# A change to a kernel

A Trainium2 kernel in Tile for eight cores. Each change is traced through the code before it is run; then its result is given, and at the end why.

## The inputs

From the reference program:

~~~python
D_MODEL = 1024
BATCH = 1
SEQ = 512
DEPTH = 1
CHUNK = 64
D_CONV = 1024
CONV_WIDTH = 3
HEAD_DIM = 64
N_HEADS = 16
D_ATT = N_HEADS * HEAD_DIM
Q_BLOCK = 128
N_GROUPS = 4
EXPERTS_PER_GROUP = 8
N_EXPERTS = N_GROUPS * EXPERTS_PER_GROUP
TOP_K = 2
D_EXPERT = 512
MOE_BLOCK = 256
EPS = 1e-6
SPLITS = (D_CONV, D_CONV, D_CONV, D_ATT, D_ATT, D_ATT, N_HEADS, D_MODEL, D_MODEL)
D_IN_PROJ = sum(SPLITS)
kernel_name = "hybrid_conv_fox_hiermoe_block"
_drawn_inputs = setup_float32
def setup_float32(seed: int = 0) -> dict:
    key = jax.random.key(0)
    ks = jax.random.split(key, 20)
    f32 = jnp.float32
    nrm = lambda k, shape, fan: jax.random.normal(k, shape, f32) * (fan ** -0.5)
    return {
        "x": jax.random.normal(ks[0], (BATCH, SEQ, D_MODEL), f32),
        "norm_mix_g": 1.0 + 0.02 * jax.random.normal(ks[1], (D_MODEL,), f32),
        "w_in": nrm(ks[2], (D_MODEL, D_IN_PROJ), D_MODEL),
        "conv_w": nrm(ks[3], (CONV_WIDTH, D_CONV), CONV_WIDTH),
        "conv_b": 0.01 * jax.random.normal(ks[4], (D_CONV,), f32),
        "b_forget": jax.random.uniform(ks[5], (N_HEADS,), f32, 1.0, 6.0),
        "w_conv_out": nrm(ks[6], (D_CONV, D_MODEL), D_CONV),
        "w_att_out": nrm(ks[7], (D_ATT, D_MODEL), D_ATT),
        "w_out": nrm(ks[8], (D_MODEL, D_MODEL), D_MODEL),
        "norm_ffn_g": 1.0 + 0.02 * jax.random.normal(ks[9], (D_MODEL,), f32),
        "w_router_group": nrm(ks[10], (D_MODEL, N_GROUPS), D_MODEL),
        "w_router_expert": nrm(ks[11], (N_GROUPS, D_MODEL, EXPERTS_PER_GROUP), D_MODEL),
        "w_e_gate": nrm(ks[12], (N_EXPERTS, D_MODEL, D_EXPERT), D_MODEL),
        "w_e_up": nrm(ks[13], (N_EXPERTS, D_MODEL, D_EXPERT), D_MODEL),
        "w_e_down": nrm(ks[14], (N_EXPERTS, D_EXPERT, D_MODEL), D_EXPERT),
        "norm_final_g": 1.0 + 0.02 * jax.random.normal(ks[15], (D_MODEL,), f32),
    }
def setup_float32(seed=0):
    import zlib
    import numpy as np
    out = dict(_drawn_inputs(seed))
    spreads = {}
    factors = {'conv_b': 4.929, 'norm_final_g': 2.864}
    for name, (base, spread) in spreads.items():
        noise = np.random.default_rng([zlib.crc32(name.encode()), seed]).standard_normal(out[name].shape)
        drawn = base * np.exp(spread * noise) if base else spread * noise
        out[name] = __import__('jax').numpy.asarray(drawn.astype(out[name].dtype))
    for name, factor in factors.items():
        out[name] = (out[name] * factor).astype(out[name].dtype)
    return out
def setup_inputs():
    return {k: jnp.asarray(v).astype(jnp.bfloat16) for k, v in setup_float32(0).items()}
~~~

## The kernel

This version passes the check below.

~~~python
import concourse.bass as bass
from concourse import mybir
from concourse.kernels.custom_comms.mesh import (
    tile_mesh_allgather_device,
    tile_mesh_alltoall_device,
)
from concourse.replica_groups import get_cc_xor_peer_info
from concourse.kernels.custom_comms.operand import DstId, remote_transfer
ALL = ("core_a", "core_b", "hbm")
G8 = [list(range(8))]
BF = mybir.dt.bfloat16
F32 = mybir.dt.float32
ALU = mybir.AluOpType
ACT = mybir.ActivationFunctionType
AX = mybir.AxisListType
S = 512
D = 1024
EPS = 1e-6
C = 64
COL = {"cb": 0, "cc": 1024, "cu": 2048, "q": 3072, "k": 4096, "v": 5120, "f": 6144, "gc": 6160, "ga": 7184}
def input_shard_spec():
    return {
        "conv_w": (None, ALL),
        "conv_b": (ALL,),
        "b_forget": (ALL,),
    }
def kernel(tc, ins, outs):
    nc = tc.nc
    V, A, P, T, Y = nc.vector, nc.scalar, nc.gpsimd, nc.tensor, nc.sync
    pid = nc.sync.partition_id()
    x = ins["x"]
    w_in = ins["w_in"]
    from contextlib import ExitStack
    ctx = ExitStack()
    cst = ctx.enter_context(tc.sbuf_pool(name="cst", bufs=1))
    ps = ctx.enter_context(tc.psum_pool(name="ps", bufs=1))
    turn = [0]
    def mm_tile(shape, dt=F32, tag=None, bufs=None):
        if tag is None:
            turn[0] = (turn[0] + 1) % 5
            tag, bufs = ("mm", 3) if turn[0] < 3 else ("pj", 2)
        return ps.tile(shape, dt, tag=tag, bufs=bufs, name=tag)
    wg = [cst.tile([128, 8, 512], BF, name=f"wg{e}") for e in range(4)]
    wu = [cst.tile([128, 8, 512], BF, name=f"wu{e}") for e in range(4)]
    w_co = cst.tile([128, 8, 512], BF, name="w_co")
    w_ao = cst.tile([128, 8, 512], BF, name="w_ao")
    w_o = cst.tile([128, 4, 1024], BF, name="w_o")
    wd = [cst.tile([128, 4, 1024], BF, name=f"wd{e}")[:] for e in range(2)]
    wd += [w[:].rearrange("p (a b) c -> p a (b c)", b=2) for w in (w_ao, w_co)]
    r1 = cst.tile([128, 8, 128], BF, name="r1")
    rg = cst.tile([128, 4, 256], BF, name="rg")
    r2 = cst.tile([128, 8, 128], BF, name="r2")
    xrcv = cst.tile([128, 512], BF, name="xrcv")
    x_own = cst.tile([128, 512], BF, name="x_own")
    g2b = cst.tile([128, 512], BF, name="g2b")
    gfb = cst.tile([128, 512], BF, name="gfb")
    wrg = cst.tile([128, 2, 4, 4], BF, name="wrg")
    wre = cst.tile([128, 4, 2, 4, 8], BF, name="wre")
    wr = cst.tile([128, 2, 4, 36], BF, name="wr")
    x1 = cst.tile([128, 512], F32, name="x1")
    h2all = cst.tile([128, 8, 512], BF, name="h2all")
    wl = cst.tile([128, 8, 4], BF, name="wl")
    zer = cst.tile([128, 512], BF, name="zer")
    bfg = cst.tile([128, 2], BF, name="bfg")
    P.dma_start(out=bfg[:], in_=ins["b_forget"][:].partition_broadcast(128))
    gv = cst.tile([1, 2, D], BF, name="gv")
    P.dma_start(out=gv[:, 0, :], in_=ins["norm_ffn_g"][:].unsqueeze(0))
    P.dma_start(out=gv[:, 1, :], in_=ins["norm_final_g"][:].unsqueeze(0))
    ident = cst.tile([128, 128], BF, name="ident")
    cmask = cst.tile([128, 128], BF, name="cmask")
    pm = cst.tile([128, 128], F32, name="pm")
    utri = cst.tile([64, 2, 64], BF, name="utri")
    ones = cst.tile([128, 128], BF, name="ones")
    iota = cst.tile([128, 64, 4], BF, name="iota")
    utriF = cst.tile([128, 128], F32, name="utriF")
    onesF = cst.tile([128, 128], F32, name="onesF")
    V.memset(zer[:], 0.0)
    def warm(n, after=None):
        with ExitStack() as es:
            if after is not None:
                es.enter_context(tc.issue_after(after.ins))
            wt = mm_tile([128, 512])
            for _ in range(n):
                T.matmul(wt[:], lhsT=zer[:, 0:128], rhs=zer[:], start=True, stop=True)
    P.memset(ident[:], 0.0)
    P.affine_select(out=ident[:], in_=ident[:], compare_op=ALU.not_equal, fill=1.0, base=0, pattern=[[-1, 128]], channel_multiplier=1)
    P.memset(cmask[:], 0.0)
    P.affine_select(out=cmask[:], in_=cmask[:], compare_op=ALU.is_ge, fill=-1e30, base=0, pattern=[[-1, 128]], channel_multiplier=1)
    V.memset(ones[:], 1.0)
    P.affine_select(out=utri[:], in_=ones[0:64, :].rearrange("p (a b) -> p a b", a=2), compare_op=ALU.is_gt, fill=0.0, base=0, pattern=[[0, 2], [1, 64]], channel_multiplier=-1)
    P.iota(iota[:], pattern=[[1, 64], [0, 4]], base=1, channel_multiplier=0, allow_small_or_imprecise_dtypes=True)
    V.memset(onesF[:], 1.0)
    P.affine_select(out=utriF[:], in_=onesF[:], compare_op=ALU.is_ge, fill=0.0, base=0, pattern=[[1, 128]], channel_multiplier=-1)
    identh = cst.tile([128, 128], BF, name="identh")
    P.tensor_scalar(out=identh[:], in0=ident[:], scalar1=0.5, scalar2=None, op0=ALU.mult)
    slot = cst.tile([128, 1], F32, name="slot")
    for h in range(2):
        P.iota(slot[h * 64 : h * 64 + 64, :], pattern=[[0, 1]], base=1, channel_multiplier=1, allow_small_or_imprecise_dtypes=True)
    epst = cst.tile([128, 1], F32, name="epst")
    V.memset(epst[:], EPS)
    for h in range(2):
        P.tensor_tensor(out=pm[:, h * 64 : h * 64 + 64], in0=ident[:, 0:64], in1=ident[:, 64:128], op=ALU.add)
    p1c = ExitStack()
    p1 = p1c.enter_context(tc.sbuf_pool(name="p1", bufs=1))
    pre = p1.tile([128, 4, 2], F32, name="pre")
    V.memset(pre[:, 0, :], 0.0)
    asm = p1.tile([128, 4, 2, 67], BF, name="asm")
    V.memset(asm[:], 0.0)
    A.preload_act_table_set("natural_log_exp_and_others")
    xs = []
    for j in range(4):
        t = p1.tile([128, D], BF, name=f"xs{j}")
        Y.dma_start(out=t[:], in_=x[0, j * 128 : (j + 1) * 128, :])
        xs.append(t)
    rows = p1.tile([12, 128], BF, name="rows")
    A.dma_start(out=rows[0:8, :], in_=ins["norm_mix_g"][:].rearrange("(k p) -> k p", p=128))
    A.dma_start(out=rows[8:11, :], in_=ins["conv_w"][:, :])
    A.dma_start(out=rows[11:12, :], in_=ins["conv_b"][:].unsqueeze(0))
    P.dma_start(out=wrg[:], in_=ins["w_router_group"][:, :].rearrange("(h p c) n -> p h c n", h=2, c=4))
    for g in range(4):
        P.dma_start(out=wre[:, g, :, :, :], in_=ins["w_router_expert"][g].rearrange("(h p c) n -> p h c n", h=2, c=4))
    P.tensor_copy(out=wr[:, :, :, 0:4], in_=wrg[:])
    for g in range(4):
        P.tensor_copy(out=wr[:, :, :, 4 + 8 * g : 12 + 8 * g], in_=wre[:, g, :, :, :])
    wv = p1.tile([128, 8, 130], BF, name="wv")
    def wslice(name, n=128):
        return w_in[:, bass.ds(pid * n + COL[name], n)].rearrange("(k p) c -> p k c", p=128)
    def small_loads():
        for h in range(2):
            hs = slice(h * 64, (h + 1) * 64)
            hc = slice(h * 512, (h + 1) * 512)
            Y.dma_start(out=x_own[hs, :], in_=x[0, bass.ds(pid * 64, 64), hc])
    Y.dma_start(out=wv[:, :, 0:128], in_=wslice("v"))
    Y.dma_start(out=wv[:, :, 128:130], in_=wslice("f", 2))
    wb = {}
    for nm in ["q", "k", "cc", "cu", "cb"]:
        wb[nm] = p1.tile([128, 8, 128], BF, name=f"w_{nm}")
        Y.dma_start(out=wb[nm][:], in_=wslice(nm))
    wgt = p1.tile([128, 8, 256], BF, name="wgt")
    Y.dma_start(out=wgt[:], in_=w_in[:, bass.ds(pid * 64 + (pid % 4) * 448 + COL["gc"], 256)].rearrange("(k p) c -> p k c", p=128))
    for i in range(2):
        wb[f"g{i}"] = wgt[:, :, i * 128 : i * 128 + 128]
    small_loads()
    half = (pid % 2) * 512
    chunks = []
    def mine(nm, e):
        return ins[nm][bass.ds(pid * 4 + e, 1), :, :].squeeze(0)
    def add_w(t, src, kt, step):
        v = src.rearrange("(k p) c -> p k c", p=128)
        for k in range(0, kt, step):
            chunks.append((t[:, k : k + step, :], v[:, k : k + step, :]))
    add_w(w_ao, ins["w_att_out"][:, bass.ds(half, 512)], 8, 2)
    add_w(w_co, ins["w_conv_out"][:, bass.ds(half, 512)], 8, 2)
    add_w(w_o, ins["w_out"][bass.ds(half, 512), :], 4, 1)
    for e in range(4):
        add_w(wg[e], mine("w_e_gate", e), 8, 2)
        add_w(wu[e], mine("w_e_up", e), 8, 2)
    for nh in range(2):
        for e in range(4):
            for h in range(2):
                cs = slice(h * 512 + nh * 256, h * 512 + nh * 256 + 256)
                chunks.append((wd[e][:, :, cs], mine("w_e_down", e)[:, cs].rearrange("(k p) c -> p k c", p=128)))
    paced = []
    def sync_dep(d, on):
        tc.add_manual_dep(
            d.ins,
            on.ins.name,
            mybir.DependencyInfo(mybir.DependencyClass.Sync, mybir.DependencyReason.DATA),
            reason="pace",
        )
    def feed(n, *gates):
        for i in range(n):
            if not chunks:
                return
            o, src = chunks.pop(0)
            d = Y.dma_start(out=o, in_=src)
            if len(paced) >= 4:
                sync_dep(d, paced[-4])
            for g in gates:
                sync_dep(d, g)
            paced.append(d)
    feed(21)
    warm(8)
    rp = mm_tile([128, 12], BF, tag="sm", bufs=1)
    lrp = T.transpose(rp[:], rows[:], ident[0:12, 0:12])
    colf = p1.tile([128, 12], F32, name="colf")
    V.tensor_copy(out=colf[:], in_=rp[:])
    cwf = colf[:, 8:12]
    warm(2, lrp)
    def spread(i, out, after):
        with tc.issue_after(after.ins):
            gp = mm_tile([128, 512])
            for h in range(2):
                T.matmul(gp[h * 64 : h * 64 + 64, :], lhsT=ones[0:1, 0:64], rhs=gv[:, i, h * 512 : h * 512 + 512], start=True, stop=True)
        A.copy(out=out[:], in_=gp[:])
    v_sb = p1.tile([128, 4, 128], BF, name="v_sb")
    f_sb = p1.tile([128, 4, 2], F32, name="f_sb")
    def vf(j):
        vp = mm_tile([128, 130])
        for k in range(8):
            T.matmul(vp[:], lhsT=xT[:, k, j * 128 : (j + 1) * 128], rhs=wv[:, k, :], start=(k == 0), stop=(k == 7))
        A.copy(out=v_sb[:, j, :], in_=vp[:, 0:128])
        V.tensor_tensor(out=f_sb[:, j, :], in0=vp[:, 128:130], in1=bfg[:], op=ALU.add)
    xT = p1.tile([128, 8, S], BF, name="xT")
    for j in range(4):
        sq = p1.tile([128, D], BF, tag="sq", bufs=2, name="sq")
        st = p1.tile([128, 3], F32, tag="st", bufs=4, name="st")
        if j == 1:
            V.scalar_tensor_tensor(out=sq[:], in0=xs[j][:], scalar=1.0, in1=xs[j][:], op0=ALU.mult, op1=ALU.mult, accum_out=st[:, 0:1])
        else:
            A.activation(out=sq[:], in_=xs[j][:], func=ACT.Square, accum_out=st[:, 0:1])
        A.activation(out=st[:, 1:2], in_=st[:, 0:1], func=ACT.Ln, scale=1.0 / D, bias=epst[:, 0:1])
        A.activation(out=st[:, 2:3], in_=st[:, 1:2], func=ACT.Exp, scale=-0.5)
        xn = p1.tile([128, D], BF, tag="xn", bufs=2, name="xn")
        V.tensor_scalar(out=xn[:], in0=xs[j][:], scalar1=st[:, 2:3], scalar2=None, op0=ALU.mult)
        tp = mm_tile([128, 8, 128], BF, tag="tp", bufs=2)
        for k in range(8):
            ltr = T.transpose(tp[:, k, :], xn[:, k * 128 : (k + 1) * 128], ident[:])
        js = slice(j * 128, (j + 1) * 128)
        V.tensor_tensor(out=xT[:, 0:5, js], in0=tp[:, 0:5, :], in1=colf[:, 0:5].unsqueeze(2).to_broadcast([128, 5, 128]), op=ALU.mult)
        for k in range(5, 8):
            A.activation(out=xT[:, k, js], in_=tp[:, k, :], func=ACT.Copy, scale=colf[:, k : k + 1])
        if j < 2:
            warm(3, ltr)
        if j >= 2:
            vf(j - 2)
    vf(2)
    vf(3)
    lastp = [None]
    def proj(nm):
        pt = mm_tile([128, 512], tag="pj", bufs=2)
        for hf in range(2):
            for k in range(8):
                lastp[0] = T.matmul(pt[:, hf * 256 : hf * 256 + 256], lhsT=wb[nm][:, k, :], rhs=xT[:, k, hf * 256 : hf * 256 + 256], start=(k == 0), stop=(k == 7))
        return pt
    qa = p1.tile([67, 2, 512], BF, name="qa")
    ka = p1.tile([67, 2, 512], BF, name="ka")
    V.memset(qa[64:67, :, :], 1.0)
    qp = proj("q")
    lq = lastp[0]
    A.copy(out=qa[0:64, 0, :], in_=qp[0:64, :])
    A.copy(out=qa[0:64, 1, :], in_=qp[64:128, :])
    lf = p1.tile([128, 4, 2], F32, name="lf")
    A.activation(out=lf[:], in_=f_sb[:], func=ACT.Abs)
    A.activation(out=lf[:], in_=lf[:], func=ACT.Exp, scale=-1.0)
    lni = A.activation(out=lf[:], in_=lf[:], func=ACT.Ln, bias=1.0)
    with tc.issue_after(lni.ins):
        A.preload_act_table_set("exp_and_others")
    V.scalar_tensor_tensor(out=lf[:], in0=f_sb[:], scalar=0.0, in1=lf[:], op0=ALU.min, op1=ALU.subtract)
    cum = mm_tile([128, 4, 2], tag="sm", bufs=1)
    V.tensor_copy(out=pre[:, 1, :], in_=lf[:, 0, :])
    V.tensor_tensor(out=pre[:, 2, :], in0=lf[:, 0, :], in1=lf[:, 1, :], op=ALU.add)
    V.tensor_tensor(out=pre[:, 3, :], in0=pre[:, 2, :], in1=lf[:, 2, :], op=ALU.add)
    with tc.issue_after(lq.ins):
        T.matmul(cum[:], lhsT=utriF[:], rhs=lf[:], start=True, stop=False)
        T.matmul(cum[:], lhsT=onesF[:], rhs=pre[:], start=False, stop=True)
    cs = p1.tile([128, 4, 2], F32, name="cs")
    V.tensor_scalar(out=cs[:], in0=cum[:], scalar1=-8.0, scalar2=None, op0=ALU.mult)
    V.tensor_copy(out=asm[:, :, :, 64], in_=cs[:])
    V.tensor_tensor(out=cs[:], in0=cs[:], in1=asm[:, :, :, 64], op=ALU.subtract)
    V.tensor_copy(out=asm[:, :, :, 65], in_=cs[:])
    V.tensor_tensor(out=asm[:, :, :, 66], in0=cs[:], in1=asm[:, :, :, 65], op=ALU.subtract)
    kp = proj("k")
    V.tensor_copy(out=ka[0:64, 0, :], in_=kp[0:64, :])
    V.tensor_copy(out=ka[0:64, 1, :], in_=kp[64:128, :])
    for h in range(2):
        ap_ = mm_tile([67, 512])
        for j in range(4):
            T.matmul(ap_[:, j * 128 : (j + 1) * 128], lhsT=asm[:, j, h, :], rhs=ident[:], start=True, stop=True)
        A.copy(out=ka[64:67, h, :], in_=ap_[64:67, :])
    v8 = lambda ap: ap.rearrange("p (s f) -> p s f", s=8)
    snd2 = p1.tile([128, 4, 2, 2, 64], BF, name="snd2")
    snd1 = p1.tile([128, 4, 2, 2, 64], BF, name="snd1")
    sndg = p1.tile([128, 4, 2, 2, 2, 64], BF, name="sndg")
    pbs = {}
    last = {}
    def scores(qb):
        n = (qb + 1) * 128
        for h in range(2):
            sp = mm_tile([128, 512], tag="mm", bufs=3)
            T.matmul(sp[:, 0:n], lhsT=qa[:, h, qb * 128 : n], rhs=ka[:, h, 0:n], start=True, stop=False)
            T.matmul(sp[:, qb * 128 : n], lhsT=ident[:], rhs=cmask[:], start=False, stop=True)
            sm = p1.tile([128, 4], F32, tag="sm", bufs=8, name="sm")
            V.reduce_max(out=sm[:, 0:1], in_=sp[:, 0:n], axis=AX.X)
            V.tensor_scalar(out=sm[:, 1:2], in0=sm[:, 0:1], scalar1=-0.125, scalar2=None, op0=ALU.mult)
            pb = p1.tile([128, 512], BF, tag="pb", bufs=8, name="pb")
            last["exp"] = A.activation(out=pb[:, 0:n], in_=sp[:, 0:n], func=ACT.Exp, scale=0.125, bias=sm[:, 1:2], accum_out=sm[:, 2:3])
            V.reciprocal(out=sm[:, 3:4], in_=sm[:, 2:3])
            V.tensor_scalar(out=pb[:, 0:n], in0=pb[:, 0:n], scalar1=sm[:, 3:4], scalar2=None, op0=ALU.mult)
            pbs[qb, h] = pb
    def weighted(qb):
        pts = []
        for h in range(2):
            tp = mm_tile([128, 4, 128], BF, tag="tp", bufs=2)
            for kb in range(qb + 1):
                T.transpose(tp[:, kb, :], pbs[qb, h][:, kb * 128 : (kb + 1) * 128], ident[:])
            pt = p1.tile([128, 4, 128], BF, tag="pt", bufs=4, name="pt")
            nc.any.tensor_copy(out=pt[:, 0 : qb + 1, :], in_=tp[:, 0 : qb + 1, :])
            pts.append(pt)
        op = mm_tile([128, 128], tag="mm", bufs=3) if qb < 2 else mm_tile([128, 128], tag="sm", bufs=1)
        for h in range(2):
            for kb in range(qb + 1):
                T.matmul(op[h * 64 : (h + 1) * 64, :], lhsT=v_sb[:, kb, h * 64 : (h + 1) * 64], rhs=pts[h][:, kb, :], start=(kb == 0), stop=(kb == qb))
        opv = op[:].rearrange("p (s f) -> p s f", s=2)
        last["own"] = A.copy(out=snd2[:, qb, 0, :, :], in_=opv)
        if qb == 0:
            last["own"] = last["att"] = A.copy(out=snd2[:, qb, 1, :, :], in_=opv[:, ::-1, :])
        else:
            V.tensor_copy(out=snd2[:, qb, 1, :, :], in_=opv[:, ::-1, :])
    cc_sb = p1.tile([128, 512], BF, name="cc_sb")
    z = p1.tile([128, 514], F32, name="z")
    acc = p1.tile([128, 512], F32, name="acc")
    V.memset(z[:, 0:2], 0.0)
    slots = lambda t: t[:].rearrange("p g b t f -> p (g b) (t f)")
    def conv_in():
        ccp = proj("cc")
        A.copy(out=cc_sb[:], in_=ccp[:])
        scores(2)
        cup = proj("cu")
        V.tensor_tensor(out=z[:, 2:514], in0=cc_sb[:], in1=cup[:], op=ALU.mult)
        A.activation(out=acc[:], in_=z[:, 2:514], func=ACT.Identity, scale=cwf[:, 2:3], bias=cwf[:, 3:4])
        V.scalar_tensor_tensor(out=acc[:], in0=z[:, 1:513], scalar=cwf[:, 1:2], in1=acc[:], op0=ALU.mult, op1=ALU.add)
        V.scalar_tensor_tensor(out=acc[:], in0=z[:, 0:512], scalar=cwf[:, 0:1], in1=acc[:], op0=ALU.mult, op1=ALU.add)
    def gate_proj(i):
        gp = proj(f"g{i}")[:].rearrange("p (g t f) -> p g t f", g=4, t=2)
        last["tanh"] = A.activation(out=sndg[:, :, 0, :, i, :], in_=gp, func=ACT.Tanh, scale=0.5)
        eng = P if i == 0 else V
        last["swap"] = eng.tensor_copy(out=sndg[:, :, 1, :, i, :], in_=sndg[:, :, 0, ::-1, i, :])
    scores(3)
    conv_in()
    weighted(3)
    cbp = proj("cb")
    v4 = lambda ap: ap.rearrange("p (g t f) -> p g t f", g=4, t=2)
    V.tensor_tensor(out=snd1[:, :, 0, :, :], in0=v4(acc[:]), in1=v4(cbp[:]), op=ALU.mult)
    for t in range(2):
        V.tensor_copy(out=snd1[:, :, 1, t, :], in_=snd1[:, :, 0, 1 - t, :])
    tile_mesh_alltoall_device(tc, r1[:], slots(snd1), replica_groups=G8, stream="c1")
    scores(1)
    gate_proj(0)
    scores(0)
    weighted(2)
    gate_proj(1)
    with tc.collective(replica_groups=G8, shared_outs=[rg[:]], sems=1, stream="cg") as cc:
        for arm in tc.SwitchCoreId([mybir.EngineType.Pool]):
            rank = arm.logical % 8
            sends, free = [], 0xFFFF
            peers = [(bit, get_cc_xor_peer_info(arm.logical, bit, node_id_4=arm.node_id_4)) for bit in (0, 2, 4, 6)]
            for bit, peer in sorted(peers, key=lambda p: bin(p[1].peer_dma_mask).count("1")):
                engines = [i for i in range(16) if free & peer.peer_dma_mask & (1 << i)][:4]
                mask = sum(1 << i for i in engines)
                free &= ~mask
                assert len(engines) == 4
                sends.append(
                    remote_transfer(
                        dst_ids=[DstId(rid=peer.peer_routing_id, pnc=peer.peer_pid)],
                        dma_engine_mask=mask,
                        remote_sem=cc.sems[0].sem,
                        src=sndg[:, (rank ^ bit) >> 1, rank & 1, :, :, :].rearrange("p b t f -> p (b t f)"),
                        dst=rg[:, rank >> 1, :],
                    )
                )
            cc.remote_dma_fused(sends)
        cc.wait_inc(cc.sems[0], 16, acquire=[rg[:]])
    weighted(1)
    weighted(0)
    tile_mesh_alltoall_device(tc, r2[:], slots(snd2), replica_groups=G8, stream="c2")
    lti, lex = last["tanh"], last["exp"]
    feed(8, lti, last["att"])
    with tc.issue_after(lti.ins), tc.issue_after(lex.ins), tc.issue_after(last["own"].ins):
        A.preload_act_table_set("natural_log_exp_and_others")
    p1c.close()
    p2c = ExitStack()
    p2 = p2c.enter_context(tc.sbuf_pool(name="p2", bufs=1, reuse_waits="tile"))
    mT = p2.tile([128, 4, 128], BF, name="mT")
    t1 = p2.tile([128, 4, 128], F32, name="t1")
    t2 = p2.tile([128, 4, 128], F32, name="t2")
    gate = lambda b, t: rg[:].rearrange("p (j b) (t c f) -> p j b t c f", b=2, t=2, c=2)[:, :, b, t, :, :]
    quad = lambda tl, t: tl[:, :, t * 64 : t * 64 + 64].rearrange("p (j c) f -> p j c f", c=2)
    yc = mm_tile([128, 4, 128])
    for cb in range(4):
        for k in range(8):
            T.matmul(yc[:, cb, :], lhsT=w_co[:, k, cb * 128 : (cb + 1) * 128], rhs=r1[:, k, :], start=(k == 0), stop=(k == 7))
    ya = mm_tile([128, 4, 128])
    for cb in range(4):
        for k in range(8):
            lya = T.matmul(ya[:, cb, :], lhsT=w_ao[:, k, cb * 128 : (cb + 1) * 128], rhs=r2[:, k, :], start=(k == 0), stop=(k == 7))
    for t in (1, 0):
        V.scalar_tensor_tensor(out=quad(t1, t), in0=gate(0, t), scalar=1.0, in1=quad(yc, t), op0=ALU.add, op1=ALU.mult)
    for t in (1, 0):
        ts = slice(t * 64, t * 64 + 64)
        V.scalar_tensor_tensor(out=quad(t2, t), in0=gate(1, t), scalar=1.0, in1=quad(ya, t), op0=ALU.add, op1=ALU.mult)
        V.tensor_tensor(out=mT[:, :, ts], in0=t1[:, :, ts], in1=t2[:, :, ts], op=ALU.add)
    lop = [None]
    def out_part(t, last):
        xps = []
        for a in range(2):
            xp = mm_tile([128, 256])
            for k in range(4):
                for h in range(2):
                    c0 = h * 512 + a * 256
                    lop[0] = T.matmul(xp[h * 64 : (h + 1) * 64, :], lhsT=mT[:, k, t * 64 : t * 64 + 64], rhs=w_o[:, k, c0 : c0 + 256], start=(k == 0), stop=last and (k == 3))
            xps.append(xp)
        return xps
    warm(4, lya)
    xpp = out_part(1, True)
    xsnd = p2.tile([128, 512], BF, name="xsnd")
    A.copy(out=xsnd[:, 0:256], in_=xpp[0][:])
    lxs = V.tensor_copy(out=xsnd[:, 256:512], in_=xpp[1][:])
    feed(5, lxs)
    with tc.collective(replica_groups=G8, shared_outs=[xrcv[:]], sems=1, stream="pair") as cc:
        for arm in tc.SwitchCoreId([mybir.EngineType.Pool]):
            peer = get_cc_xor_peer_info(arm.logical, 1, node_id_4=arm.node_id_4)
            cc.remote_dma(
                xrcv[:],
                xsnd[:],
                remote_sem=cc.sems[0],
                dma_engine_mask=peer.peer_dma_mask,
                pid=peer.peer_pid,
                routing_id=peer.peer_routing_id,
            )
        cc.wait_inc(cc.sems[0], 16, acquire=[xrcv[:]])
    xp = out_part(0, False)
    spread(0, g2b, lop[0])
    spread(1, gfb, lop[0])
    x1g = p2.tile([128, 512], F32, name="x1g")
    for i in range(2):
        T.matmul(xp[i][:], lhsT=ident[:], rhs=xrcv[:, i * 256 : i * 256 + 256], start=False, stop=True)
    for i in range(2):
        cs = slice(i * 256, i * 256 + 256)
        V.scalar_tensor_tensor(out=x1[:, cs], in0=xp[i][:], scalar=0.5, in1=x_own[:, cs], op0=ALU.mult, op1=ALU.add)
    def norm_rstd(src, nm, n, after=None):
        sq = p2.tile([128, n, 512 // n], BF, name=f"sq_{nm}")
        st = p2.tile([128, 4], F32, name=f"st_{nm}")
        pp = mm_tile([128, 1], tag="sm", bufs=1)
        for i in range(n):
            if i == 0:
                A.activation(out=sq[:, i, :], in_=src[:, i, :], func=ACT.Square, accum_out=st[:, i : i + 1])
            else:
                V.scalar_tensor_tensor(out=sq[:, i, :], in0=src[:, i, :], scalar=1.0, in1=src[:, i, :], op0=ALU.mult, op1=ALU.mult, accum_out=st[:, i : i + 1])
            with ExitStack() as es:
                if after is not None:
                    es.enter_context(tc.issue_after(after.ins))
                T.matmul(pp[:], lhsT=pm[:], rhs=st[:, i : i + 1], start=(i == 0), stop=(i == n - 1))
        A.activation(out=st[:, 2:3], in_=pp[:], func=ACT.Ln, scale=1.0 / D, bias=epst[:, 0:1])
        A.activation(out=st[:, 3:4], in_=st[:, 2:3], func=ACT.Exp, scale=-0.5)
        return st[:, 3:4]
    h2 = p2.tile([128, 512], BF, name="h2")
    rs = norm_rstd(x1[:].rearrange("p (a b) -> p a b", a=2), "ffn", 2)
    for i in range(2):
        cs = slice(i * 256, i * 256 + 256)
        V.tensor_tensor(out=x1g[:, cs], in0=x1[:, cs], in1=g2b[:, cs], op=ALU.mult)
    lh2 = A.activation(out=h2[:, 256:512], in_=x1g[:, 256:512], func=ACT.Copy, scale=rs)
    V.tensor_scalar(out=h2[:, 0:256], in0=x1g[:, 0:256], scalar1=rs, scalar2=None, op0=ALU.mult)
    tile_mesh_allgather_device(tc, h2all[:], h2[:], "R p f -> S p R f", replica_groups=G8, stream="c3")
    feed(2, lh2)
    h2T = p2.tile([128, 4, 2, 2, 64], BF, name="h2T")
    for ci in range(2):
        tp = mm_tile([128, 2, 128], BF, tag="tp", bufs=2)
        for c2 in range(2):
            lht = T.transpose(tp[:, c2, :], h2[:].rearrange("p (f c) -> p c f", c=4)[:, 2 * ci + c2, :], ident[:])
        dst = h2T[:, 2 * ci : 2 * ci + 2, :, :, :].rearrange("p c h v i -> p (c h) v i")
        src = tp[:].rearrange("p c (h i) -> p (c h) i", h=2).unsqueeze(2).to_broadcast([128, 4, 2, 64])
        if ci == 0:
            A.copy(out=dst, in_=src)
        else:
            V.tensor_copy(out=dst, in_=src)
    warm(2, lht)
    lg = mm_tile([128, 36], tag="sm", bufs=1)
    for k in range(8):
        h, c = k // 4, k % 4
        llg = T.matmul(lg[:], lhsT=h2T[:, c, h, :, :].rearrange("p a b -> p (a b)"), rhs=wr[:, h, c, :], start=(k == 0), stop=(k == 7))
    warm(8, llg)
    rt = p2.tile([128, 16], F32, name="rt")
    lem = p2.tile([128, 4, 8], F32, name="lem")
    ex = p2.tile([128, 32], F32, name="ex")
    pen = p2.tile([128, 4], F32, name="pen")
    eg = p2.tile([128, 4], F32, name="eg")
    lems = lem[:].rearrange("p a b -> p (a b)")
    V.reduce_max(out=rt[:, 0:1], in_=lg[:, 0:4], axis=AX.X)
    V.tensor_scalar(out=pen[:], in0=lg[:, 0:4], scalar1=rt[:, 0:1], scalar2=-1e30, op0=ALU.is_lt, op1=ALU.mult)
    V.tensor_scalar(out=eg[:], in0=lg[:, 0:4], scalar1=rt[:, 0:1], scalar2=None, op0=ALU.subtract)
    A.activation(out=eg[:], in_=eg[:], func=ACT.Exp, accum_out=rt[:, 1:2])
    V.tensor_tensor(out=lem[:], in0=lg[:, 4:36].rearrange("p (a b) -> p a b", a=4), in1=pen[:].unsqueeze(2).to_broadcast([128, 4, 8]), op=ALU.add)
    V.max(out=rt[:, 8:16], in_=lems)
    V.tensor_scalar(out=ex[:], in0=lems, scalar1=rt[:, 8:9], scalar2=None, op0=ALU.subtract)
    lri = A.activation(out=ex[:], in_=ex[:], func=ACT.Exp)
    with tc.issue_after(lri.ins):
        A.preload_act_table_set("exp_and_others")
    wz = p2.tile([128, 32], F32, name="wz")
    V.scalar_tensor_tensor(out=wz[:], in0=lems, scalar=rt[:, 9:10], in1=ex[:], op0=ALU.is_ge, op1=ALU.mult, accum_out=rt[:, 2:3])
    V.tensor_tensor(out=rt[:, 3:4], in0=rt[:, 1:2], in1=rt[:, 2:3], op=ALU.mult)
    V.reciprocal(out=rt[:, 4:5], in_=rt[:, 3:4])
    wsnd = p2.tile([128, 8, 4], BF, name="wsnd")
    lws = V.tensor_scalar(out=wsnd[:].rearrange("p a b -> p (a b)"), in0=wz[:], scalar1=rt[:, 4:5], scalar2=None, op0=ALU.mult)
    tile_mesh_alltoall_device(tc, wl[:], wsnd[:], replica_groups=G8, stream="c4")
    wall = p2.tile([128, 8, 32], BF, name="wall")
    tile_mesh_allgather_device(tc, wall[:], wsnd[:].rearrange("p a b -> p (a b)"), "R p f -> S p R f", replica_groups=G8, stream="c5")
    feed(len(chunks), lws)
    msk = p2.tile([128, 9, 4], BF, name="msk")
    V.memset(msk[:, 8, :], 0.0)
    V.tensor_scalar(out=msk[:, 0:8, :], in0=wl[:], scalar1=0.0, scalar2=None, op0=ALU.is_gt)
    pos = mm_tile([128, 9, 4], tag="sm", bufs=1)
    T.matmul(pos[:], lhsT=utri[:].rearrange("p a b -> p (a b)"), rhs=msk[0:64, :, :], start=True, stop=False)
    for r in range(8):
        lpos = T.matmul(pos[:, r + 1 :, :], lhsT=ones[0:64, :], rhs=msk[0:64, r : r + 1, :].to_broadcast([64, 8 - r, 4]), start=False, stop=(r == 7))
    def tok_rows(src, rhs, nm):
        by2 = p2.tile([128, 4, 4], BF, name=nm)
        for h in range(2):
            hs = slice(h * 64, h * 64 + 64)
            V.tensor_copy(out=by2[hs, :, :], in_=src[hs, :, :].rearrange("p (q h) e -> p q h e", h=2)[:, :, h, :])
        res = []
        for pr in range(2):
            o = mm_tile([128, 512], tag="tp", bufs=2)
            for q in range(4):
                for ep in range(2):
                    e = 2 * pr + ep
                    T.matmul(
                        o[ep * 64 : ep * 64 + 64, q * 128 : (q + 1) * 128],
                        lhsT=by2[:, q, e : e + 1].to_broadcast([128, 64]),
                        rhs=rhs[:],
                        start=True,
                        stop=True,
                    )
            res.append(o)
        return res
    wT = p2.tile([128, 2, 512], BF, name="wT")
    for pr, o in enumerate(tok_rows(wl, identh, "wl2")):
        A.copy(out=wT[:, pr, :], in_=o[:])
    p1t = p2.tile([128, 8, 4], BF, name="p1t")
    V.scalar_tensor_tensor(out=p1t[:], in0=pos[:, 0:8, :], scalar=1.0, in1=msk[:, 0:8, :], op0=ALU.add, op1=ALU.mult)
    sel = p2.tile([128, 8, C, 4], BF, name="sel")
    for q in range(2):
        rr = slice(4 * q, 4 * q + 4)
        V.tensor_tensor(
            out=sel[:, rr, :, :],
            in0=iota[:].unsqueeze(1).to_broadcast([128, 4, C, 4]),
            in1=p1t[:, rr, :].unsqueeze(2).to_broadcast([128, 4, C, 4]),
            op=ALU.is_equal,
        )
    selm = sel[:].rearrange("p r j e -> p r (j e)")
    def open_bank(bank, after):
        with tc.issue_after(after.ins):
            T.matmul(bank, lhsT=zer[:, 0:128], rhs=zer[:], start=True, stop=False)
    xg = p2.tile([128, 8, 256], BF, name="xg")
    for cp in range(2):
        gps = [mm_tile([128, 2, 256]) for _ in range(2)]
        if cp == 0:
            for gp in gps:
                open_bank(gp[:].rearrange("p a b -> p (a b)"), llg)
        order = [(r, c2) for c2 in range(2) for r in range(8)]
        if cp == 0:
            order.sort(key=lambda rc: rc[0] // 4)
        for i, (r, c2) in enumerate(order):
            c = cp * 2 + c2
            for h in range(2):
                hs = slice(h * 64, h * 64 + 64)
                lgt = T.matmul(
                    gps[h][:, c2, :],
                    lhsT=h2all[hs, r, c * 128 : (c + 1) * 128],
                    rhs=selm[hs, r, :],
                    start=(cp == 1 and r == 0),
                    stop=(i == 15 if cp == 0 else r == 7),
                )
        for h in range(2):
            nc.any.tensor_copy(
                out=xg[:, h * 4 + cp * 2 : h * 4 + cp * 2 + 2, :].rearrange("p k (e j) -> p k e j", e=4),
                in_=gps[h][:].rearrange("p k (j e) -> p k e j", e=4),
            )
    def sel_rows():
        pT = tok_rows(p1t, ident, "p1t2")
        selT = p2.tile([128, 2, 512], BF, name="selT")
        for pr in range(2):
            V.scalar_tensor_tensor(out=selT[:, pr, :], in0=pT[pr][:], scalar=slot[:, 0:1], in1=wT[:, pr, :], op0=ALU.is_equal, op1=ALU.mult)
        mall = p2.tile([128, 8, 32], BF, name="mall")
        V.tensor_scalar(out=mall[:], in0=wall[:], scalar1=0.0, scalar2=None, op0=ALU.is_gt)
        cnt = mm_tile([128, 32], tag="sm", bufs=1)
        for r in range(8):
            T.matmul(cnt[:], lhsT=ones[0:64, :], rhs=mall[0:64, r, :], start=(r == 0), stop=(r == 7))
        top = p2.tile([1, 1], mybir.dt.int32, name="top")
        V.reduce_max(out=top[:], in_=cnt[0:1, :], axis=AX.X)
        return selT, top, mall
    hts = []
    for e in range(4):
        au = mm_tile([128, 2, 4, C])
        steps = [(gi, ft, k) for gi in range(2) for ft in range(4) for k in range(8)]
        if e == 0:
            open_bank(au[:].rearrange("p a b c -> p (a b c)"), lgt)
            steps.sort(key=lambda t: t[2] % 4 // 2)
        for i, (gi, ft, k) in enumerate(steps):
            w = (wg[e], wu[e])[gi]
            T.matmul(
                au[:, gi, ft, :],
                lhsT=w[:, k, ft * 128 : (ft + 1) * 128],
                rhs=xg[:, k, e * C : (e + 1) * C],
                start=(e > 0 and k == 0),
                stop=(k == 7 if e > 0 else i == 63),
            )
        th = p2.tile([128, 4, C], F32, tag="th", bufs=2, name="th")
        lth = A.activation(out=th[:], in_=au[:, 0, :, :], func=ACT.Tanh, scale=0.5)
        V.scalar_tensor_tensor(out=th[:], in0=th[:], scalar=1.0, in1=au[:, 0, :, :], op0=ALU.add, op1=ALU.mult)
        ht = p2.tile([128, 4, C], BF, tag="ht", bufs=4, name="ht")
        V.tensor_tensor(out=ht[:], in0=th[:], in1=au[:, 1, :, :], op=ALU.mult)
        hts.append(ht)
        if e == 1:
            selT, top, mall = sel_rows()
    with tc.issue_after(lth.ins):
        A.preload_act_table_set("natural_log_exp_and_others")
    ye = p2.tile([128, 2, 2, 512], BF, name="ye")
    ysnd = p2.tile([128, 2, 8, 256], BF, tag="big2", name="ysnd")
    yrcv = p2.tile([128, 2, 8, 256], BF, tag="big1", name="yrcv")
    def down(nh, pr):
        yp = mm_tile([128, 2, 256])
        for ft in range(4):
            for ep in range(2):
                T.matmul(
                    yp[ep * 64 : (ep + 1) * 64, :, :],
                    lhsT=hts[pr * 2 + ep][:, ft, :],
                    rhs=wd[pr * 2 + ep][:, ft, :].rearrange("p (h n c) -> p h n c", h=2, n=2)[:, :, nh, :],
                    start=(ft == 0),
                    stop=(ft == 3),
                )
        if pr == 0:
            A.copy(out=ye[:, nh, pr, :], in_=yp[:].rearrange("p a b -> p (a b)"))
        else:
            V.tensor_copy(out=ye[:, nh, pr, :], in_=yp[:].rearrange("p a b -> p (a b)"))
    def scatter(nh, s2s):
        for s2 in s2s:
            yp = mm_tile([128, 2, 256])
            for si in range(2):
                s = 2 * s2 + si
                for pr in range(2):
                    for h in range(2):
                        T.matmul(yp[h * 64 : (h + 1) * 64, si, :], lhsT=selT[:, pr, s * 64 : (s + 1) * 64], rhs=ye[:, nh, pr, h * 256 : (h + 1) * 256], start=(pr == 0), stop=(pr == 1))
            if s2 % 2 == 0:
                A.copy(out=ysnd[:, nh, 2 * s2 : 2 * s2 + 2, :], in_=yp[:])
            else:
                V.tensor_copy(out=ysnd[:, nh, 2 * s2 : 2 * s2 + 2, :], in_=yp[:])
    def exchange(nh):
        tile_mesh_alltoall_device(tc, yrcv[:, nh, :, :], ysnd[:, nh, :, :], replica_groups=G8, stream=f"y{nh}")
    down(0, 0)
    down(0, 1)
    down(1, 0)
    scatter(0, (0, 1))
    down(1, 1)
    scatter(0, (2, 3))
    exchange(0)
    scatter(1, range(4))
    exchange(1)
    most = nc.values_load(top[:], min_val=0, max_val=S)
    with tc.If(most > C):
        pall = mm_tile([128, 8, 32], tag="mm", bufs=3)
        T.matmul(pall[:], lhsT=utri[:].rearrange("p a b -> p (a b)"), rhs=mall[0:64, :, :], start=True, stop=False)
        for r in range(7):
            T.matmul(pall[:, r + 1 :, :], lhsT=ones[0:64, :], rhs=mall[0:64, r : r + 1, :].to_broadcast([64, 7 - r, 32]), start=False, stop=(r == 6))
        over = p2.tile([128, 8, 32], BF, name="over")
        V.scalar_tensor_tensor(out=over[:], in0=pall[:], scalar=C - 0.5, in1=wall[:], op0=ALU.is_gt, op1=ALU.mult)
        myw = p2.tile([128, 32], BF, name="myw")
        Y.dma_start(out=myw[:], in_=over[:, bass.ds(pid, 1), :].squeeze(1))
        with tc.For_i(0, 32, 1) as e:
            one = lambda nm: ins[nm][bass.ds(e, 1), :, :].squeeze(0)
            Y.dma_start(out=wg[0][:].rearrange("p (h c) n -> p h c n", h=2), in_=one("w_e_gate").rearrange("(h p c) n -> p h c n", h=2, c=4))
            Y.dma_start(out=wu[0][:].rearrange("p (h c) n -> p h c n", h=2), in_=one("w_e_up").rearrange("(h p c) n -> p h c n", h=2, c=4))
            Y.dma_start(out=wd[0], in_=one("w_e_down").rearrange("(k p) c -> p k c", p=128))
            we = p2.tile([128, 1], F32, name="we")
            V.tensor_copy(out=we[:], in_=myw[:, bass.ds(e, 1)])
            gu = []
            for w in (wg[0], wu[0]):
                pt = mm_tile([128, 512], tag="mm", bufs=3)
                for k in range(8):
                    T.matmul(pt[:], lhsT=h2T[:, k % 4, k // 4, :, :].rearrange("p a b -> p (a b)"), rhs=w[:, k, :], start=(k == 0), stop=(k == 7))
                gu.append(pt)
            sg = p2.tile([128, 512], F32, name="sg")
            V.tensor_scalar(out=sg[:], in0=gu[0][:], scalar1=-80.0, scalar2=None, op0=ALU.max)
            A.activation(out=sg[:], in_=sg[:], func=ACT.Exp, scale=-1.0)
            V.tensor_scalar(out=sg[:], in0=sg[:], scalar1=1.0, scalar2=None, op0=ALU.add)
            V.reciprocal(out=sg[:], in_=sg[:])
            V.tensor_tensor(out=sg[:], in0=sg[:], in1=gu[0][:], op=ALU.mult)
            hb = p2.tile([128, 512], BF, name="hb")
            V.tensor_tensor(out=hb[:], in0=sg[:], in1=gu[1][:], op=ALU.mult)
            tp = mm_tile([128, 4, 64], BF, tag="tp", bufs=2)
            for ft in range(4):
                T.transpose(tp[:, ft, :], hb[0:64, ft * 128 : (ft + 1) * 128], ident[0:64, 0:64])
            hbT = p2.tile([128, 4, 64], BF, name="hbT")
            V.tensor_copy(out=hbT[:], in_=tp[:])
            dn = mm_tile([128, 512], tag="pj", bufs=2)
            for ft in range(4):
                for h in range(2):
                    T.matmul(dn[h * 64 : (h + 1) * 64, :], lhsT=hbT[:, ft, :], rhs=wd[0][:, ft, h * 512 : (h + 1) * 512], start=(ft == 0), stop=(ft == 3))
            V.scalar_tensor_tensor(out=x1[:], in0=dn[:], scalar=we[:, 0:1], in1=x1[:], op0=ALU.mult, op1=ALU.add)
    fp = mm_tile([128, 2, 256])
    xf = p2.tile([128, 2, 256], F32, name="xf")
    xfg = p2.tile([128, 2, 256], F32, name="xfg")
    x1v = x1[:].rearrange("p (a b) -> p a b", a=2)
    for nh in range(2):
        for r in range(8):
            lsum = T.matmul(fp[:, nh, :], lhsT=ident[:], rhs=yrcv[:, nh, r, :], start=(r == 0), stop=(r == 7))
        V.tensor_tensor(out=xf[:, nh, :], in0=fp[:, nh, :], in1=x1v[:, nh, :], op=ALU.add)
        V.tensor_tensor(out=xfg[:, nh, :], in0=xf[:, nh, :], in1=gfb[:, nh * 256 : nh * 256 + 256], op=ALU.mult)
        if nh == 0:
            warm(2, lsum)
    rs = norm_rstd(xf[:], "fin", 2, lsum)
    o_sb = p2.tile([128, 2, 256], BF, name="o_sb")
    fin = p2.tile([128, 2, 8, 256], BF, tag="big2", name="fin")
    for nh in range(2):
        if nh == 0:
            V.tensor_scalar(out=o_sb[:, nh, :], in0=xfg[:, nh, :], scalar1=rs, scalar2=None, op0=ALU.mult)
        else:
            A.activation(out=o_sb[:, nh, :], in_=xfg[:, nh, :], func=ACT.Copy, scale=rs)
        tile_mesh_allgather_device(tc, fin[:, nh, :, :], o_sb[:, nh, :], "R p f -> S p R f", replica_groups=G8, stream=f"f{nh}")
    for nh in range(2):
        for h in range(2):
            eng = Y if h == 0 else A
            c0 = h * 512 + nh * 256
            eng.dma_start(
                out=outs[0][0, :, c0 : c0 + 256].rearrange("(r i) f -> i r f", i=64),
                in_=fin[h * 64 : (h + 1) * 64, nh, :, :],
            )
    p2c.close()
    ctx.close()
~~~

## The check

Each version is built for the chip and then run in the instruction-level simulator with its race detector on. The run must end, and the outputs must be finite and agree with the reference within bounds. A version can fail by a data race, a semaphore race, a deadlock, NaN or inf, wrong values, a read of memory that it has not written, or a refusal by the build. The simulator fills memory that was never written with NaN and refuses most reads of bytes that still belong to an earlier tile. Tile gives a tile its slot at its first write; tiles of one tag take their slots in the order in which the code first writes them, while other ready work may be reordered; a deadlock over slots is found when the kernel is built.

## Change 1, to the kernel above

~~~diff
--- before.py
+++ after.py
@@ -428,7 +428,7 @@
     for i in range(2):
         cs = slice(i * 256, i * 256 + 256)
         V.scalar_tensor_tensor(out=x1[:, cs], in0=xp[i][:], scalar=0.5, in1=x_own[:, cs], op0=ALU.mult, op1=ALU.add)
-    def norm_rstd(src, nm, n, after=None):
+    def norm_rstd(src, nm, n, after=None, scaled=None):
         sq = p2.tile([128, n, 512 // n], BF, name=f"sq_{nm}")
         st = p2.tile([128, 4], F32, name=f"st_{nm}")
         pp = mm_tile([128, 1], tag="sm", bufs=1)
@@ -436,19 +436,20 @@
             if i == 0:
                 A.activation(out=sq[:, i, :], in_=src[:, i, :], func=ACT.Square, accum_out=st[:, i : i + 1])
             else:
-                V.scalar_tensor_tensor(out=sq[:, i, :], in0=src[:, i, :], scalar=1.0, in1=src[:, i, :], op0=ALU.mult, op1=ALU.mult, accum_out=st[:, i : i + 1])
+                lsq = V.scalar_tensor_tensor(out=sq[:, i, :], in0=src[:, i, :], scalar=1.0, in1=src[:, i, :], op0=ALU.mult, op1=ALU.mult, accum_out=st[:, i : i + 1])
             with ExitStack() as es:
                 if after is not None:
                     es.enter_context(tc.issue_after(after.ins))
                 T.matmul(pp[:], lhsT=pm[:], rhs=st[:, i : i + 1], start=(i == 0), stop=(i == n - 1))
+        if scaled is not None:
+            for i in range(n):
+                with tc.issue_after(lsq.ins):
+                    V.tensor_tensor(out=scaled[0][:, i, :], in0=src[:, i, :], in1=scaled[1][:, i * 256 : i * 256 + 256], op=ALU.mult)
         A.activation(out=st[:, 2:3], in_=pp[:], func=ACT.Ln, scale=1.0 / D, bias=epst[:, 0:1])
         A.activation(out=st[:, 3:4], in_=st[:, 2:3], func=ACT.Exp, scale=-0.5)
         return st[:, 3:4]
     h2 = p2.tile([128, 512], BF, name="h2")
-    rs = norm_rstd(x1[:].rearrange("p (a b) -> p a b", a=2), "ffn", 2)
-    for i in range(2):
-        cs = slice(i * 256, i * 256 + 256)
-        V.tensor_tensor(out=x1g[:, cs], in0=x1[:, cs], in1=g2b[:, cs], op=ALU.mult)
+    rs = norm_rstd(x1[:].rearrange("p (a b) -> p a b", a=2), "ffn", 2, None, (x1g[:].rearrange("p (a b) -> p a b", a=2), g2b))
     lh2 = A.activation(out=h2[:, 256:512], in_=x1g[:, 256:512], func=ACT.Copy, scale=rs)
     V.tensor_scalar(out=h2[:, 0:256], in0=x1g[:, 0:256], scalar1=rs, scalar2=None, op0=ALU.mult)
     tile_mesh_allgather_device(tc, h2all[:], h2[:], "R p f -> S p R f", replica_groups=G8, stream="c3")
@@ -687,33 +688,39 @@
                 for h in range(2):
                     T.matmul(dn[h * 64 : (h + 1) * 64, :], lhsT=hbT[:, ft, :], rhs=wd[0][:, ft, h * 512 : (h + 1) * 512], start=(ft == 0), stop=(ft == 3))
             V.scalar_tensor_tensor(out=x1[:], in0=dn[:], scalar=we[:, 0:1], in1=x1[:], op0=ALU.mult, op1=ALU.add)
-    fp = mm_tile([128, 2, 256])
+    fps = [mm_tile([128, 256]) for _ in range(2)]
     xf = p2.tile([128, 2, 256], F32, name="xf")
     xfg = p2.tile([128, 2, 256], F32, name="xfg")
     x1v = x1[:].rearrange("p (a b) -> p a b", a=2)
     for nh in range(2):
         for r in range(8):
-            lsum = T.matmul(fp[:, nh, :], lhsT=ident[:], rhs=yrcv[:, nh, r, :], start=(r == 0), stop=(r == 7))
-        V.tensor_tensor(out=xf[:, nh, :], in0=fp[:, nh, :], in1=x1v[:, nh, :], op=ALU.add)
-        V.tensor_tensor(out=xfg[:, nh, :], in0=xf[:, nh, :], in1=gfb[:, nh * 256 : nh * 256 + 256], op=ALU.mult)
+            lsum = T.matmul(fps[nh][:], lhsT=ident[:], rhs=yrcv[:, nh, r, :], start=(r == 0), stop=(r == 7))
+        V.tensor_tensor(out=xf[:, nh, :], in0=fps[nh][:], in1=x1v[:, nh, :], op=ALU.add)
         if nh == 0:
             warm(2, lsum)
-    rs = norm_rstd(xf[:], "fin", 2, lsum)
+    rs = norm_rstd(xf[:], "fin", 2, lsum, (xfg, gfb))
     o_sb = p2.tile([128, 2, 256], BF, name="o_sb")
-    fin = p2.tile([128, 2, 8, 256], BF, tag="big2", name="fin")
-    for nh in range(2):
-        if nh == 0:
-            V.tensor_scalar(out=o_sb[:, nh, :], in0=xfg[:, nh, :], scalar1=rs, scalar2=None, op0=ALU.mult)
-        else:
-            A.activation(out=o_sb[:, nh, :], in_=xfg[:, nh, :], func=ACT.Copy, scale=rs)
-        tile_mesh_allgather_device(tc, fin[:, nh, :, :], o_sb[:, nh, :], "R p f -> S p R f", replica_groups=G8, stream=f"f{nh}")
-    for nh in range(2):
-        for h in range(2):
-            eng = Y if h == 0 else A
-            c0 = h * 512 + nh * 256
-            eng.dma_start(
-                out=outs[0][0, :, c0 : c0 + 256].rearrange("(r i) f -> i r f", i=64),
-                in_=fin[h * 64 : (h + 1) * 64, nh, :, :],
+    fin = p2.tile([128, 8, 2, 256], BF, tag="big2", name="fin")
+    V.tensor_scalar(out=o_sb[:, 0, :], in0=xfg[:, 0, :], scalar1=rs, scalar2=None, op0=ALU.mult)
+    A.activation(out=o_sb[:, 1, :], in_=xfg[:, 1, :], func=ACT.Copy, scale=rs)
+    with tc.collective(replica_groups=G8, shared_outs=[fin[:]], sems=1, stream="fin") as cc:
+        for arm in tc.SwitchCoreId([mybir.EngineType.Pool, mybir.EngineType.SP]):
+            rank = arm.logical % 8
+            peer = get_cc_xor_peer_info(arm.logical, rank, node_id_4=arm.node_id_4)
+            cc.remote_dma(
+                fin[:, rank, :, :].rearrange("p a b -> p (a b)"),
+                o_sb[:].rearrange("p a b -> p (a b)"),
+                remote_sem=cc.sems[0],
+                dma_engine_mask=peer.peer_dma_mask,
+                pid=peer.peer_pid,
+                routing_id=peer.peer_routing_id,
             )
+            if rank == 0:
+                cc.wait_inc(cc.sems[0], 4 * 16 + 4 * 8, acquire=[fin[:]])
+                for h in range(2):
+                    Y.dma_start(
+                        out=outs[0][0, :, h * 512 : h * 512 + 512].rearrange("(r i) f -> i r f", i=64),
+                        in_=fin[h * 64 : (h + 1) * 64, :, :, :].rearrange("p r a b -> p r (a b)"),
+                    )
     p2c.close()
     ctx.close()
~~~

### Trace

1. Hunks in order.
- `norm_rstd` gains `scaled=None`.
- Inside it the Vector square is named `lsq`, and a loop of two `V.tensor_tensor` into `scaled[0]` is added under `tc.issue_after(lsq.ins)`.
- The call for "ffn" passes an `x1g` view and `g2b`, and the separate `x1g` loop is removed.
- `fp`, one PSUM tile [128, 2, 256], becomes `fps`, two tiles [128, 256]. The `xfg` product moves into `norm_rstd`.
- `fin` changes from [128, 2, 8, 256] to [128, 8, 2, 256], same tag `big2`.
- Two mesh all-gathers f0 and f1 become one hand-written collective "fin", with one semaphore, remote DMAs to one peer, and a wait of `4 * 16 + 4 * 8`.
- The four output DMAs on SP and ACT become two on SP, under `if rank == 0:`.

2. Is `lsq` bound before its use? Both calls pass `n=2`. Trip i=0 takes the ScalarE square; trip i=1 binds `lsq = V.scalar_tensor_tensor(...)`. The `scaled` loop follows both trips, so the name exists. The edge runs from a later Vector instruction to an earlier one, and `lsq` reads only `src`, so no cycle forms.

3. Are the operands of the moved products right? For "ffn", `scaled[0]` is `x1g` as [128, 2, 256], `src` is `x1` in the same view, and `scaled[1][:, i * 256 : i * 256 + 256]` slices `g2b`. i=0 covers columns 0 to 255 and i=1 covers 256 to 511, the same products as before. `x1g` is read by `lh2` and by the Vector scaling of `h2`, both coded after the call returns. For "fin", `xfg[:, i, :]` and `gfb` give the same pairing. `g2b` and `gfb` are filled by `spread` before either use. All operands lie in SBUF and the shapes are [128, 256]. Nothing is read before its writer.

4. Does the "fin" norm still see complete data? `xf[:, nh, :]` is written for nh=0 and nh=1 from `fps[nh]` plus `x1v`. The squares read `xf` afterwards. `lsum` passed to the call is the last matmul of nh=1, as before, and the `pp` matmuls queue behind it on TensorE. Their data come from `st`, which needs `xf`, which needs those same matmuls, so the direction agrees.

5. Can the two PSUM tiles deadlock over slots? First writes run `fps[0]`, then the `warm(2, lsum)` tile, then `fps[1]`. Tags come from `turn`: three of five go to "pj" with two slots and two to "mm" with three. `fps[0]` is released by the Vector add of nh=0, which needs only its own eight matmuls and `x1`. The warm tile has no reader and is released after its matmuls. Earlier holders are scatter tiles evacuated into `ysnd`, or tiles inside the `If`. Even if all three shared "pj", the third would at most wait for the first, and the first's release does not depend on the third. The tile count per tag never forms a loop.

6. Accumulation flags: in `fps[nh]` r=0 has `start=True`, r=7 has `stop=True`. Each is its own tile, and Tile gives live tiles separate banks. Previously both groups shared one bank; the split also removes the bank-level ordering between the nh=0 add and the nh=1 matmuls. Values are unchanged.

7. Does `fin` read another tile's bytes? `big2` in pool `p2` has one slot, held by `ysnd`, 2*8*256*2 = 8192 bytes per partition. `fin` has 8*2*256*2 = 8192 bytes. Its first write is the collective, declared by `shared_outs=[fin[:]]`, which needs `ysnd` released on the receiving core. The y0 and y1 sends read `ysnd`, and `yrcv` data precede `o_sb`. Only core 0's `fin` is a target; the readiness signalling lives in `tc.collective`, whose body is not printed.

8. Who is the peer? `get_cc_xor_peer_info(arm.logical, rank, ...)` with `rank = arm.logical % 8`: rank 0 xor 0 = 0, rank 3 xor 3 = 0, rank 7 xor 7 = 0. Every core sends to core 0, into `fin[:, rank, :, :]`, a distinct 1024-byte stripe per partition. The source `o_sb` is [128, 512] bf16, also 1024 bytes. No two senders touch the same bytes.

9. Does 96 match the increments? In the "pair" exchange the full `peer_dma_mask` for bit 1 is waited as 16. In "cg" four sends of four engines each are waited as 16, so an increment counts engines. There the masks are sorted by `bin(...).count("1")`, so popcounts differ between peers. Receiving from xor distances 0 to 7, `4 * 16 + 4 * 8` = 96 states four peers with sixteen engines and four with eight. The mask table is not printed; the sort, the assertion of four engines each and the pair wait are consistent with it. A larger real total would let the wait pass early; a smaller one would hang. Nothing printed contradicts 96.

10. Semaphore sharing: all eight senders raise one semaphore and the wait asks for the full sum. The Trainium skill's DMA page warns that a shared semaphore can be filled by the next DMA's early completions; here there is no next DMA on it, so the full sum implies all data landed, given step 9.

11. Is the wait legal inside an arm? Pool and SP are both listed in `SwitchCoreId`, the remote DMA and output DMAs run there, and `acquire=[fin[:]]` ties `fin` to the wait before `Y.dma_start`. On cores 1 to 7 no increment arrives and nobody waits, so none hangs there. How the builder places `wait_inc` is unseen.

12. Output indexing on core 0: partition h*64+i, stripe r, column a*256+b. Destination row r*64+i, column h*512 + a*256 + b. `x_own` on core `pid` holds token pid*64+i and half h at the same place. Both DMAs are [64, 8, 512] on each side, and h=0,1 cover all 1024 columns.

13. What of cores 1 to 7? Before, every core wrote its whole `outs[0]`. Now only rank 0 writes it; the others' copies stay unwritten. If the check reads every core's copy, NaN from unwritten memory appears. The kernel declares only `input_shard_spec` and no output layout, so printed lines do not say which copy is compared. A single full result exists on core 0.

14. Weighing: norm moves, PSUM split, slot reuse, stripes and output indexing close on printed lines. Two points stay open: the 96, and whether one core's output suffices. The riskiest new access is the read of `fin` by the SP output DMAs, closed by `cc.wait_inc(cc.sems[0], 4 * 16 + 4 * 8, acquire=[fin[:]])`. The forecast is a pass, with unwritten outputs on the other seven cores as the main alternative.

Verdict before the run: it passes the check (chance of passing: 64 in 100).

### Result

The version passed the check.

## Why change 1 passed

A near version read memory that it had not written, or went out of bounds:

~~~text
concourse.bass_interp.WorkerFailure: Worker process crashed during simulation: 2 (exit code 1), 3 (exit code 1), 4 (exit code 1), 5 (exit code 1), 6 (exit code 1), 7 (exit code 1)
Worker 2 raised RuntimeError: Attempt to read data for sbuf tensor fin_2723 (id: 159) accessed memory that's potentially conflicting with
- ysnd_2462 (line 610, id: 146)
(The other workers' errors are in this exception's `raised`, and on stderr.)
~~~

From that version to this one:

~~~diff
--- before.py
+++ after.py
@@ -705,5 +705,5 @@
     A.activation(out=o_sb[:, 1, :], in_=xfg[:, 1, :], func=ACT.Copy, scale=rs)
     with tc.collective(replica_groups=G8, shared_outs=[fin[:]], sems=1, stream="fin") as cc:
-        for arm in tc.SwitchCoreId([mybir.EngineType.Pool]):
+        for arm in tc.SwitchCoreId([mybir.EngineType.Pool, mybir.EngineType.SP]):
             rank = arm.logical % 8
             peer = get_cc_xor_peer_info(arm.logical, rank, node_id_4=arm.node_id_4)
@@ -718,10 +718,9 @@
             if rank == 0:
                 cc.wait_inc(cc.sems[0], 4 * 16 + 4 * 8, acquire=[fin[:]])
-    for h in range(2):
-        eng = Y if h == 0 else A
-        eng.dma_start(
-            out=outs[0][0, :, h * 512 : h * 512 + 512].rearrange("(r i) f -> i r f", i=64),
-            in_=fin[h * 64 : (h + 1) * 64, :, :, :].rearrange("p r a b -> p r (a b)"),
-        )
+                for h in range(2):
+                    Y.dma_start(
+                        out=outs[0][0, :, h * 512 : h * 512 + 512].rearrange("(r i) f -> i r f", i=64),
+                        in_=fin[h * 64 : (h + 1) * 64, :, :, :].rearrange("p r a b -> p r (a b)"),
+                    )
     p2c.close()
     ctx.close()
~~~

`peer = get_cc_xor_peer_info(arm.logical, rank, node_id_4=arm.node_id_4)` with `rank = arm.logical % 8` gives `rank ^ rank = 0`, so every core sends to core 0. Core 0's `fin` receives eight stripes of 1024 bytes per partition; on the other cores no data arrives. `fin` shares tag `big2`, one slot, with `ysnd`, 8192 bytes each.

The break would come most easily from an output DMA that reads `fin` on a core that received nothing. The passing version issues both `Y.dma_start` reads inside `if rank == 0:`, in arms for Pool and SP, after `cc.wait_inc(cc.sems[0], 4 * 16 + 4 * 8, acquire=[fin[:]])`. That line holds no engine; it makes core 0's later accesses of `fin` wait for 96.

The near version read `fin` after the join on every core. The join pads the other arms to the count, so the wait was satisfied without any data there. Its message names `fin_2723` against `ysnd_2462` for worker 2: the slot still held the sent rows. Workers 2 to 7 are listed. The deciding rule, that bytes of an earlier tile may not be read, comes from the message and the stated check.

On a chip. No chip run of this version is shown, and a pass in the simulator leaves that open.

The trace in hindsight. Steps 7, 8 and 12 carry the pass: "Only core 0's `fin` is a target", every send goes there, and the stripes map to the output. No step says outright that `if rank == 0:` keeps the other cores from reading the `ysnd` slot, and step 14 credits only the `wait_inc` line, which the failing near version also has.

Step 5 is false: "three of five go to "pj" with two slots and two to "mm" with three". `("mm", 3) if turn[0] < 3 else ("pj", 2)` sends 0, 1, 2 to `mm` and 3, 4 to `pj`.

Steps 9 and 13 rested on unprinted masks and an unprinted output comparison; the run accepts 96 and one core's output. Steps 7 and 11 left collective internals open. Step 11's "nobody waits" on cores 1 to 7 is also wrong: the join pads their arms to 96 and the end of the kernel waits for every announced count, so they do not hang because of the padding.

To carry over. When an all-gather is replaced by sends to one core, check that every read of the receive tile stands under that core's arm, since a wait after the join does not put data on the others.
